# A change to a kernel

A Trainium2 kernel in Tile. Each change is traced through the code before it is run; then its result is given, and at the end why.

## The inputs

From the reference program:

~~~python
D_MODEL = 2048
BATCH = 1
SEQ = 512
DEPTH = 1
GRID_W = 64
CTX_LEN = 256
FOURIER_GROUPS = 4
FOURIER_GROUP_W = 128
FOURIER_W = FOURIER_GROUPS * FOURIER_GROUP_W
MLA_HEADS = 8
Q_RANK = 512
KV_RANK = 256
QK_NOPE = 128
QK_ROPE = 64
QK_HEAD = QK_NOPE + QK_ROPE
V_HEAD = 128
ROPE_THETA = 10000.0
AXIS_PAIRS = QK_ROPE // 4
Q_BLOCK = 128
CONV_W = 512
CONV_K = 3
N_BRANCH = 3
D_FF = ((8 * D_MODEL // 3 + 255) // 256) * 256
N_MOD = 6
RMS_EPS = 1e-6
OFF_F = 0
OFF_CQ = OFF_F + FOURIER_W
OFF_CKV = OFF_CQ + Q_RANK
OFF_KR = OFF_CKV + KV_RANK
OFF_CX = OFF_KR + QK_ROPE
OFF_CB = OFF_CX + CONV_W
OFF_CC = OFF_CB + CONV_W
OFF_G = OFF_CC + CONV_W
N_IN = OFF_G + N_BRANCH * D_MODEL
kernel_name = "hybrid_fourier_mla_shortconv_dit"
_first_inputs = setup_inputs
_narrow_inputs = setup_inputs
~~~

The reference program's inputs, by name, type and shape:

~~~text
x: float32 [1, 512, 2048]
c: float32 [1, 2048]
ctx: float32 [1, 256, 2048]
c_ctx: float32 [2048]
w_ada: float32 [1, 2048, 12288]
b_ada: float32 [1, 12288]
norm_mix: float32 [1, 2048]
norm_ffn: float32 [1, 2048]
w_in: float32 [1, 2048, 9024]
b_gate: float32 [1, 6144]
q_a_norm: float32 [1, 512]
kv_a_norm: float32 [1, 256]
w_uq: float32 [1, 512, 1536]
w_ukv: float32 [1, 256, 2048]
q_norm: float32 [1, 192]
k_norm: float32 [1, 192]
w_f_out: float32 [1, 512, 2048]
w_mla_out: float32 [1, 1024, 2048]
conv_w: float32 [1, 3, 512]
w_conv_out: float32 [1, 512, 2048]
w_out: float32 [1, 2048, 2048]
w_ffn_gate: float32 [1, 2048, 5632]
w_ffn_up: float32 [1, 2048, 5632]
w_ffn_down: float32 [1, 5632, 2048]
~~~

## The kernel

This version passes the check below.

~~~python
import math
from contextlib import ExitStack
import concourse.bass as bass
import concourse.tile as tile
from concourse import mybir
from concourse.masks import make_identity
from concourse._compat import with_exitstack
F32 = mybir.dt.float32
F32R = mybir.dt.float32r
BF16 = mybir.dt.bfloat16
AF = mybir.ActivationFunctionType
ALU = mybir.AluOpType
AX = mybir.AxisListType
PS = bass.MemoryType.PSUM
DR = bass.MemoryType.DRAM
P = 128
T = 512
D = 2048
KT = D // P
NCTX = 256
DFF = 5632
H = 8
NOPE = 128
ROPE = 64
KEYS = T + NCTX
OFF_CQ, OFF_CKV, OFF_CX, OFF_CB, OFF_CC, OFF_G = 512, 1024, 1344, 1856, 2368, 2880
EPS = 1e-6
@with_exitstack
def hybrid_block(ctx: ExitStack, tc: tile.TileContext, I, out):
    nc = tc.nc
    mul, add, sub = ALU.mult, ALU.add, ALU.subtract
    w_ada, w_in = I["w_ada"][0], I["w_in"][0]
    w_uq, w_ukv = I["w_uq"][0], I["w_ukv"][0]
    const = ctx.enter_context(tc.tile_pool(name="const", bufs=1))
    tmp = ctx.enter_context(tc.tile_pool(name="tmp", bufs=3))
    small = ctx.enter_context(tc.tile_pool(name="small", bufs=2))
    ypool = ctx.enter_context(tc.tile_pool(name="ypool", bufs=8))
    dram = ctx.enter_context(tc.tile_pool(name="dram", bufs=1, space=DR))
    def t2(name="t2"):
        return tmp.tile([P, 512], F32, tag="t2", name=name)
    def yt(name, dt):
        return ypool.tile([P, 2, 512], dt, tag="yt", name=name)
    def tk(t):
        return slice(t * P, (t + 1) * P)
    def split_load(src, a, n):
        raw = stage.tile([P, a, n], F32, tag="raw", name="raw")
        nc.sync.dma_start(raw, src)
        hi = stage.tile([P, a, n], F32R, tag="whi", name="whi")
        lo = stage.tile([P, a, n], F32R, tag="wlo", name="wlo")
        nc.scalar.copy(hi, raw)
        nc.vector.tensor_tensor(lo, raw, hi.bitcast(F32), op=sub)
        return hi, lo
    def wblk(w, k0, nk, c0, n):
        return split_load(w[k0 * P:(k0 + nk) * P, c0:c0 + n].rearrange("(k p) n -> p k n", p=P), nk, n)
    def mm3(ps, a, b, start, stop):
        nc.tensor.matmul(ps, a[0], b[0], start=start, stop=False)
        nc.tensor.matmul(ps, a[1], b[0], start=False, stop=False)
        nc.tensor.matmul(ps, a[0], b[1], start=False, stop=stop)
    def split_to(hi, lo, src):
        nc.scalar.copy(hi, src)
        nc.vector.tensor_tensor(lo, src, hi.bitcast(F32), op=sub)
    ident = const.tile([P, P], F32, name="ident")
    make_identity(nc, ident)
    ones = const.tile([P, P], F32, name="ones")
    nc.vector.memset(ones, 1.0)
    sel = const.tile([P, 2, P], F32R, name="sel")
    nc.gpsimd.memset(sel.bitcast(F32), 0.0)
    for i in range(2):
        nc.scalar.copy(sel[:, i, i:i + 1], ones[:, :1])
    mhalf = const.tile([P, 8], F32, name="mhalf")
    nc.vector.memset(mhalf, -0.5)
    cols = const.tile([P, P], F32, name="cols")
    cols2 = const.tile([P, P], F32, name="cols2")
    C_C, C_CC, C_NM, C_NF, C_BG, C_QA, C_KVA, C_QN, C_KN = 0, 16, 32, 48, 64, 112, 116, 118, 119
    C2_BA, C2_CW = 0, 96
    def rsq(dst, v):
        nc.gpsimd.tensor_tensor(dst, v, mhalf[:, :v.shape[-1]], op=ALU.pow)
    silc = const.tile([P, 32], F32, name="silc")
    modc = const.tile([P, 4, 16], F32, name="modc")
    a2 = const.tile([P, 16], F32, name="a2")
    AL = const.tile([P, KT, 2], F32, name="AL")
    SH = const.tile([P, KT, 2], F32, name="SH")
    gqk = const.tile([P, 1], F32, name="gqk")
    st_q = const.tile([P, 4], F32, name="st_q")
    rcq = const.tile([P, 4], F32, name="rcq")
    rcq2 = const.tile([P, 4], F32, name="rcq2")
    st_kv = const.tile([P, 6], F32, name="st_kv")
    rkv = const.tile([P, 6], F32, name="rkv")
    rkv2 = const.tile([P, 6], F32, name="rkv2")
    krss = const.tile([P, 6], F32, name="krss")
    krot = const.tile([P, 6, ROPE], F32, name="krot")
    spx = [dram.tile([P, 2, 512], F32, name=f"spx{i}") for i in range(8)]
    spa = [dram.tile([P, 512], F32, name=f"spa{i}") for i in range(KT)]
    spg = [dram.tile([P, 512], F32, name=f"spg{i}") for i in range(KT)]
    actx = ExitStack()
    actp = actx.enter_context(tc.tile_pool(name="act1", bufs=16, reuse_waits="tile"))
    stage = actx.enter_context(tc.tile_pool(name="stage1", bufs=3, reuse_waits="tile"))
    sx = ExitStack()
    spool = sx.enter_context(tc.tile_pool(name="spool", bufs=6, reuse_waits="tile"))
    rx = ExitStack()
    rawpool = rx.enter_context(tc.tile_pool(name="rawpool", bufs=5, side="right", reuse_waits="tile"))
    psx = ExitStack()
    psp = psx.enter_context(tc.tile_pool(name="ps0", bufs=5, space=PS, reuse_waits="tile"))
    def bank(tag, name, bufs):
        return psp.tile([P, 512], F32, tag=tag, name=name, bufs=bufs)
    def act(name, dt):
        return actp.tile([P, 2, 512], dt, tag="act", name=name)
    order = ExitStack()
    order.enter_context(tc.manual_schedule(engines={mybir.EngineType.SP}))
    xs = small.tile([P, 4, 2], F32, name="xs", bufs=1)
    xT = [yt(f"xT{i}", F32) for i in range(8)]
    def load_tok(src, nt, half, ss, poolf):
        r = []
        for t in range(nt):
            x = poolf()
            nc.sync.dma_start(x, src[t * P:(t + 1) * P, half * 1024:(half + 1) * 1024])
            r.append(x)
        tok_stats(r, half, ss)
        return r
    def tok_stats(r, half, ss):
        for t, x in enumerate(r):
            junk = tmp.tile([P, 1024], BF16, tag="junk", name="junk", bufs=1)
            nc.scalar.activation(junk, x, AF.Square, accum_out=ss[:, t, half:half + 1])
    xr_ = [load_tok(I["x"][0], 4, 0, xs, lambda: spool.tile([P, 1024], F32, tag="s", name="xtok")),
           load_tok(I["x"][0], 4, 1, xs, lambda: actp.tile([P, 1024], F32, tag="act", name="xtok"))]
    rows = t2("rows")
    rows2 = t2("rows2")
    def load_rows(dst, r0, ap, n):
        (nc.scalar if dst is rows else nc.gpsimd).dma_start(dst[r0:r0 + n, :P], ap)
    load_rows(rows, C_C, I["c"].rearrange("o (k p) -> (o k) p", p=P), 16)
    load_rows(rows, C_CC, I["c_ctx"].rearrange("(k p) -> k p", p=P), 16)
    load_rows(rows, C_NM, I["norm_mix"].rearrange("o (k p) -> (o k) p", p=P), 16)
    load_rows(rows, C_NF, I["norm_ffn"].rearrange("o (k p) -> (o k) p", p=P), 16)
    load_rows(rows, C_BG, I["b_gate"].rearrange("o (k p) -> (o k) p", p=P), 48)
    load_rows(rows, C_QA, I["q_a_norm"].rearrange("o (k p) -> (o k) p", p=P), 4)
    load_rows(rows, C_KVA, I["kv_a_norm"].rearrange("o (k p) -> (o k) p", p=P), 2)
    load_rows(rows, C_QN, I["q_norm"][:, :NOPE], 1)
    load_rows(rows, C_KN, I["k_norm"][:, :NOPE], 1)
    load_rows(rows2, C2_BA, I["b_ada"].rearrange("o (k p) -> (o k) p", p=P), 96)
    load_rows(rows2, C2_CW, I["conv_w"][0].rearrange("w (k p) -> (w k) p", p=P), 12)
    def x_tr(half):
        r = xr_[half]
        for k in range(8):
            kt = half * 8 + k
            pt = bank("tp", "ptx", 2)
            for t in range(4):
                nc.tensor.transpose(pt[:, t * P:(t + 1) * P], r[t][:, k * P:(k + 1) * P], ident)
            if half == 0 or k % 2 == 0:
                nc.vector.tensor_copy(xT[kt // 2][:, kt % 2], pt)
            else:
                nc.scalar.copy(xT[kt // 2][:, kt % 2], pt)
    x_tr(0)
    pt = bank("tp", "pt", 2)
    nc.tensor.transpose(pt[:, :120], rows[:120, :P], ident[:120, :120])
    nc.vector.tensor_copy(cols[:, :120], pt[:, :120])
    pt = bank("tp", "pt", 2)
    nc.tensor.transpose(pt[:, :108], rows2[:108, :P], ident[:108, :108])
    nc.vector.tensor_copy(cols2[:, :108], pt[:, :108])
    nc.scalar.activation(silc, cols[:, :32], AF.Silu)
    nc.vector.tensor_tensor(gqk, cols[:, C_QN:C_QN + 1], cols[:, C_KN:C_KN + 1], op=mul)
    cst = [actp.tile([P, 8, P], F32R, tag="act", name=f"cst{i}") for i in range(2)]
    for i in range(2):
        nc.gpsimd.memset(cst[i].bitcast(F32), 0.0)
        for l in range(2):
            s = silc[:, 16 * l + 8 * i:16 * l + 8 * i + 8]
            nc.scalar.copy(cst[i][:, :, 2 * l], s)
            nc.vector.tensor_tensor(cst[i][:, :, 2 * l + 1], s, cst[i][:, :, 2 * l].bitcast(F32), op=sub)
    x_tr(1)
    def bcast_rows(dst, rs, n):
        pt = bank("tp", "ptb", 2)
        for t in range(n):
            dg = small.tile([P, P], F32, tag="dg", name="dg", bufs=2)
            nc.vector.tensor_scalar(dg, ident, rs[:, t:t + 1], None, op0=mul)
            nc.tensor.matmul(pt[:, t * P:(t + 1) * P], ones, dg, start=True, stop=True)
        nc.vector.tensor_copy(dst, pt[:, :n * P])
    def row_rstd(ss, n, width):
        ms = small.tile([P, 8], F32, tag="ms", name="ms")
        nc.vector.tensor_tensor(ms[:, :n], ss[:, :, 0], ss[:, :, 1], op=add)
        nc.vector.tensor_scalar(ms[:, :n], ms[:, :n], 1.0 / width, EPS, op0=mul, op1=add)
        rs = small.tile([P, 8], F32, tag="rs", name="rs")
        rsq(rs[:, :n], ms[:, :n])
        return rs
    rbc = spool.tile([P, 512], F32, tag="rbc", name="rbc", bufs=1)
    bcast_rows(rbc, row_rstd(xs, 4, D), 4)
    hh = [None] * 8
    hl = [None] * 8
    hch = [None] * 4
    hcl = [None] * 4
    rbc_c = spool.tile([P, NCTX], F32, tag="rbcc", name="rbc_c", bufs=1)
    POOL_UNITS = (0, 2, 4)
    fps = [bank("ps", f"fps{t}", 5) for t in range(4)]
    fq = []
    def f_step(n=1):
        for _ in range(n):
            if fq:
                c, j, t, fw = fq.pop(0)
                mm3(fps[t], (hh[c][:, j, tk(t)], hl[c][:, j, tk(t)]), fw,
                    c == 0 and j == 0, c == 7 and j == 1)
    for c in range(8):
        gv = bank("gv", "gv", 1) if c % 2 else bank("ps", "gv", 5)
        late = []
        for k2 in range(8):
            if k2 % 2:
                raw = stage.tile([P, 2, 2, 256], F32, tag="raw", name="raws")
            else:
                raw = rawpool.tile([P, 2, 2, 256], F32, tag="raws", name="raws", bufs=4)
            for s in range(2):
                nc.sync.dma_start(raw[:, :, s], w_ada[k2 * 256:(k2 + 1) * 256, s * D + c * 256:s * D + (c + 1) * 256]
                                  .rearrange("(k p) n -> p k n", p=P))
            rf = raw.rearrange("p k s n -> p k (s n)")
            hi = stage.tile([P, 2, 512], F32R, tag="whi", name="whi")
            lo = stage.tile([P, 2, 512], F32R, tag="wlo", name="wlo")
            nc.scalar.copy(hi, rf)
            eng = nc.gpsimd if k2 in POOL_UNITS else nc.vector
            eng.tensor_tensor(lo, rf, hi.bitcast(F32), op=sub)
            for j in range(2):
                kt = 2 * k2 + j
                nc.tensor.matmul(gv, cst[kt // 8][:, kt % 8], hi[:, j], start=kt == 0, stop=False)
            late.append((k2, lo))
            f_step()
            if len(late) > 1 or k2 == 7:
                for u, lo in late:
                    for j in range(2):
                        kt = 2 * u + j
                        nc.tensor.matmul(gv, cst[kt // 8][:, kt % 8], lo[:, j], start=False, stop=kt == KT - 1)
                late = []
        g4 = t2("g4")
        nc.vector.tensor_copy(g4[:4], gv[:4])
        pt = bank("tp", "ptg", 2)
        for j in range(4):
            nc.tensor.transpose(pt[:, 4 * j:4 * j + 4], g4[:4, j * P:(j + 1) * P], ident[:4, :4])
        gs = small.tile([P, 4, 2, 2], F32, tag="gs", name="gs")
        nc.vector.tensor_copy(gs.rearrange("p a b c -> p (a b c)"), pt[:, :16])
        g2 = small.tile([P, 4, 2], F32, tag="g2", name="g2")
        nc.vector.tensor_tensor(g2, gs[:, :, :, 0], gs[:, :, :, 1], op=add)
        for l in range(2):
            nc.vector.tensor_tensor(SH[:, 2 * c:2 * c + 2, l], g2[:, 0:2, l],
                                    cols2[:, C2_BA + 2 * c:C2_BA + 2 * c + 2], op=add)
            nc.vector.tensor_tensor(g2[:, 2:4, l], g2[:, 2:4, l],
                                    cols2[:, C2_BA + 16 + 2 * c:C2_BA + 16 + 2 * c + 2], op=add)
            nc.vector.scalar_tensor_tensor(AL[:, 2 * c:2 * c + 2, l], g2[:, 2:4, l], 1.0,
                                           cols[:, C_NM + 2 * c:C_NM + 2 * c + 2], op0=add, op1=mul)
        hh[c] = act(f"hh{c}", F32R)
        hl[c] = act(f"hl{c}", F32R)
        for j in range(2):
            kt = 2 * c + j
            u = t2("u")
            nc.vector.scalar_tensor_tensor(u, xT[c][:, j], AL[:, kt, 0:1], rbc, op0=mul, op1=mul)
            nc.scalar.activation(hh[c][:, j], u, AF.Identity, bias=SH[:, kt, 0:1])
            nc.vector.scalar_tensor_tensor(hl[c][:, j], u, SH[:, kt, 0:1], hh[c][:, j].bitcast(F32), op0=add, op1=sub)
        rawf = stage.tile([P, 2, 512], F32, tag="raw", name="rawf")
        nc.sync.dma_start(rawf, w_in[2 * c * P:2 * (c + 1) * P, 0:512].rearrange("(k p) n -> p k n", p=P))
        for j in range(2):
            fhi = rawpool.tile([P, 512], F32R, tag="fhi", name="fhi", bufs=3)
            flo = rawpool.tile([P, 512], F32R, tag="flo", name="flo", bufs=3)
            split_to(fhi, flo, rawf[:, j])
            fq += [(c, j, t, (fhi, flo)) for t in range(4)]
    f_step(8)
    Fh = [spool.tile([P, 2, 512], F32R, tag="s", name=f"Fh{i}") for i in range(2)]
    Fl = [spool.tile([P, 2, 512], F32R, tag="s", name=f"Fl{i}") for i in range(2)]
    for t in range(4):
        split_to(Fh[t // 2][:, t % 2], Fl[t // 2][:, t % 2], fps[t])
    def hk(kt, sl=slice(None)):
        return hh[kt // 2][:, kt % 2, sl], hl[kt // 2][:, kt % 2, sl]
    mod_steps = []
    mod_acc = [None]
    def mod_step(b, kt):
        raw = stage.tile([P, 1024], F32, tag="raw", name="raw")
        nc.sync.dma_start(raw, w_ada[kt * P:(kt + 1) * P, 2 * D + b * 1024:2 * D + (b + 1) * 1024])
        if kt == 0:
            mod_acc[0] = apool.tile([P, 1024], F32, tag="macc", name="macc", bufs=1)
            nc.vector.tensor_scalar(mod_acc[0], raw, silc[:, 0:1], None, op0=mul)
        else:
            nc.vector.scalar_tensor_tensor(mod_acc[0], raw, silc[:, kt:kt + 1], mod_acc[0], op0=mul, op1=add)
        if kt == KT - 1:
            acc = mod_acc[0]
            pt = bank("tp", "ptm", 2)
            hi = stage.tile([P, 2, 512], F32R, tag="whi", name="mhi")
            lo = stage.tile([P, 2, 512], F32R, tag="wlo", name="mlo")
            split_to(hi, lo, acc.rearrange("p (a n) -> p a n", a=2))
            for i in range(2):
                nc.tensor.matmul(pt, sel[:, i], hi[:, i], start=i == 0, stop=False)
                nc.tensor.matmul(pt, sel[:, i], lo[:, i], start=False, stop=i == 1)
            r2 = t2("r2")
            nc.vector.tensor_copy(r2[:2], pt[:2])
            pc = bank("tp", "ptn", 2)
            for j in range(4):
                nc.tensor.transpose(pc[:, 2 * j:2 * j + 2], r2[:2, tk(j)], ident[:2, :2])
            m, k0 = b // 2, (b % 2) * 8
            nc.vector.tensor_tensor(modc[:, m, k0:k0 + 8].rearrange("p (i j) -> p j i", i=2),
                                    pc[:, :8].rearrange("p (j i) -> p j i", i=2),
                                    cols2[:, C2_BA + 32 + b * 8:C2_BA + 40 + b * 8].rearrange("p (i j) -> p j i", i=2), op=add)
    for b in range(8):
        for kt in range(KT):
            mod_steps.append((b, kt))
    def mods(n=1):
        for _ in range(n):
            if mod_steps:
                mod_step(*mod_steps.pop(0))
    rx.close()
    cqx = ExitStack()
    cqp = cqx.enter_context(tc.tile_pool(name="cqp", bufs=4, side="right", reuse_waits="tile"))
    cqr = [spool.tile([P, 2, 512], F32, tag="s", name=f"cqr{i}") for i in range(2)]
    ctok = [[None, None], [None, None]]
    cqps = [bank("ps", f"cqp{t}", 5) for t in range(4)]
    for k2 in range(8):
        w = wblk(w_in, 2 * k2, 2, OFF_CQ, 512)
        nc.sync.dma_start(spx[k2], xT[k2])
        if 2 <= k2 < 6:
            i, t = (k2 - 2) // 2, k2 % 2
            ctok[i][t] = ypool.tile([P, 1024], F32, tag="yt", name="ctok")
            nc.sync.dma_start(ctok[i][t], I["ctx"][0][tk(t), i * 1024:(i + 1) * 1024])
        for j in range(2):
            kt = 2 * k2 + j
            for t in range(4):
                mm3(cqps[t], hk(kt, tk(t)), (w[0][:, j], w[1][:, j]), kt == 0, kt == KT - 1)
    for t in range(4):
        junk = tmp.tile([P, 1024], BF16, tag="junk", name="junk", bufs=1)
        nc.scalar.activation(junk[:, :512], cqps[t], AF.Square, accum_out=st_q[:, t:t + 1])
        nc.vector.tensor_copy(cqr[t // 2][:, t % 2], cqps[t])
    nc.vector.tensor_scalar(st_q, st_q, 1.0 / 512, EPS, op0=mul, op1=add)
    rsq(rcq, st_q)
    nc.vector.scalar_tensor_tensor(rcq2, rcq, 1.0 / 192, rcq, op0=mul, op1=mul)
    cqT = [[cqp.tile([P, 512], F32R, tag="cq3", name=f"cqT{j}{s}", bufs=8) for s in range(2)] for j in range(4)]
    for j in range(4):
        g = cols[:, C_QA + j:C_QA + j + 1]
        pt = bank("tp", "ptq", 2)
        for t in range(4):
            nc.tensor.transpose(pt[:, tk(t)], cqr[t // 2][:, t % 2, j * P:(j + 1) * P], ident)
        nc.scalar.activation(cqT[j][0], pt, AF.Copy, scale=g)
        nc.vector.scalar_tensor_tensor(cqT[j][1], pt, g, cqT[j][0].bitcast(F32), op0=mul, op1=sub)
    order.close()
    cs = small.tile([P, 2, 2], F32, name="cs", bufs=1)
    for half in range(2):
        tok_stats(ctok[half], half, cs)
    bcast_rows(rbc_c, row_rstd(cs, 2, D), 2)
    for q in range(4):
        hch[q] = ypool.tile([P, 4, NCTX], F32R, tag="yt", name=f"hch{q}")
        hcl[q] = ypool.tile([P, 4, NCTX], F32R, tag="yt", name=f"hcl{q}")
        for j2 in range(2):
            pt = bank("tp", "ptc", 2)
            for j in range(2):
                for t in range(2):
                    k = (4 * q + 2 * j2 + j) % 8
                    nc.tensor.transpose(pt[:, j * 256 + t * P:j * 256 + (t + 1) * P], ctok[q // 2][t][:, tk(k)], ident)
            for j in range(2):
                kt = 4 * q + 2 * j2 + j
                hj = hch[q][:, 2 * j2 + j]
                u = t2("uc")
                nc.vector.scalar_tensor_tensor(u[:, :NCTX], pt[:, j * 256:j * 256 + 256], AL[:, kt, 1:2], rbc_c, op0=mul, op1=mul)
                nc.scalar.activation(hj, u[:, :NCTX], AF.Identity, bias=SH[:, kt, 1:2])
                nc.vector.scalar_tensor_tensor(hcl[q][:, 2 * j2 + j], u[:, :NCTX], SH[:, kt, 1:2], hj.bitcast(F32),
                                               op0=add, op1=sub)
    kvp = [bank("ps", f"kvp{t}", 5) for t in range(5)] + [bank("gv", "kvp5", 1)]
    for k2 in range(8):
        w = wblk(w_in, 2 * k2, 2, OFF_CKV, 320)
        for j in range(2):
            kt = 2 * k2 + j
            ww = (w[0][:, j], w[1][:, j])
            for t in range(6):
                lhs = hk(kt, tk(t)) if t < 4 else (hch[kt // 4][:, kt % 4, tk(t - 4)], hcl[kt // 4][:, kt % 4, tk(t - 4)])
                mm3(kvp[t][:, :320], lhs, ww, kt == 0, kt == KT - 1)
    kvr = [spool.tile([P, 3, 320], F32, tag="s", name=f"kvr{i}") for i in range(2)]
    for t in range(6):
        junk = tmp.tile([P, 1024], BF16, tag="junk", name="junk", bufs=1)
        nc.scalar.activation(junk[:, :256], kvp[t][:, :256], AF.Square, accum_out=st_kv[:, t:t + 1])
        nc.scalar.activation(junk[:, :64], kvp[t][:, 256:320], AF.Square, accum_out=krss[:, t:t + 1])
        nc.vector.tensor_copy(kvr[t // 3][:, t % 3], kvp[t][:, :320])
    psx.close()
    psx = ExitStack()
    psp = psx.enter_context(tc.tile_pool(name="ps1", bufs=6, space=PS, reuse_waits="tile"))
    gx = ExitStack()
    gpool = gx.enter_context(tc.tile_pool(name="gpool", bufs=8, side="right", reuse_waits="tile"))
    nc.vector.tensor_scalar(st_kv, st_kv, 1.0 / 256, EPS, op0=mul, op1=add)
    rsq(rkv, st_kv)
    nc.vector.scalar_tensor_tensor(rkv2, rkv, 1.0 / 192, rkv, op0=mul, op1=mul)
    nc.vector.tensor_scalar(krss, krss, 1.0 / 192, EPS, op0=mul, op1=add)
    def rope_tables(pool, gain, name):
        cs = t2("rcs")[:, :256].rearrange("p (t s f) -> p t s f", t=4, s=2)
        nc.sync.dma_start(cs, I["rope"].rearrange("(t p) (s f) -> p t s f", p=P, s=2))
        gb = const.tile([P, ROPE], F32, name="gb" + name)
        nc.sync.dma_start(gb, gain[0, NOPE:].partition_broadcast(P))
        C = pool.tile([P, 4, ROPE], F32, tag="C" + name, name="C" + name, bufs=1)
        S = pool.tile([P, 4, ROPE], F32, tag="S" + name, name="S" + name, bufs=1)
        g1 = gb[:, 0:32].unsqueeze(1).broadcast_to([P, 4, 32])
        g2 = gb[:, 32:64].unsqueeze(1).broadcast_to([P, 4, 32])
        nc.vector.tensor_tensor(C[:, :, :32], cs[:, :, 0], g1, op=mul)
        nc.vector.tensor_tensor(C[:, :, 32:], cs[:, :, 0], g2, op=mul)
        nc.vector.scalar_tensor_tensor(S[:, :, :32], cs[:, :, 1], -1.0, g2, op0=mul, op1=mul)
        nc.vector.tensor_tensor(S[:, :, 32:], cs[:, :, 1], g1, op=mul)
        return C, S, gb
    Ck, Sk, gk = rope_tables(gpool, I["k_norm"], "k")
    for t in range(6):
        kr = kvr[t // 3][:, t % 3, 256:320]
        if t < 4:
            a = small.tile([P, 2, ROPE], F32, tag="ra", name="ra")
            b = small.tile([P, 2, ROPE], F32, tag="rb", name="rb")
            nc.vector.tensor_tensor(a[:, 0], kr, Ck[:, t], op=mul)
            nc.vector.tensor_tensor(b[:, 0, :32], kr[:, 32:], Sk[:, t, :32], op=mul)
            nc.vector.tensor_tensor(b[:, 0, 32:], kr[:, :32], Sk[:, t, 32:], op=mul)
            nc.vector.tensor_tensor(krot[:, t], a[:, 0], b[:, 0], op=add)
        else:
            nc.vector.tensor_tensor(krot[:, t], kr, gk, op=mul)
    ckvT = [[cqp.tile([P, KEYS], F32R, tag="cq2", name=f"ckvT{j}{s}", bufs=4) for s in range(2)] for j in range(2)]
    for j in range(2):
        g = cols[:, C_KVA + j:C_KVA + j + 1]
        for (t0, nt) in ((0, 4), (4, 2)):
            pt = bank("tp", "ptk", 2)
            for t in range(t0, t0 + nt):
                nc.tensor.transpose(pt[:, tk(t - t0)], kvr[t // 3][:, t % 3, j * P:(j + 1) * P], ident)
            dst = slice(t0 * P, (t0 + nt) * P)
            nc.scalar.activation(ckvT[j][0][:, dst], pt[:, :nt * P], AF.Copy, scale=g)
            nc.vector.scalar_tensor_tensor(ckvT[j][1][:, dst], pt[:, :nt * P], g, ckvT[j][0][:, dst].bitcast(F32),
                                           op0=mul, op1=sub)
    TH = T // 2 + 2
    G = [ypool.tile([P, 2, 2, TH], F32R, tag="yt", name=f"G{g}") for g in range(4)]
    for tr in range(2):
        gp = [bank("ps", f"gp{g}", 6) for g in range(4)]
        for u in range(2):
            w = split_load(I["dft_t"][tr, u * 256:(u + 1) * 256].rearrange("(k p) n -> p k n", p=P), 2, TH)
            for j in range(2):
                t = 2 * u + j
                for g in range(4):
                    gsl = tk(g)
                    mm3(gp[g][:, :TH], (Fh[u][:, j, gsl], Fl[u][:, j, gsl]), (w[0][:, j], w[1][:, j]), t == 0, t == 3)
        for g in range(4):
            split_to(G[g][:, 0, tr], G[g][:, 1, tr], gp[g][:, :TH])
    dc = split_load(I["dft_c"].rearrange("s p n -> p s n"), 2, P)
    fTh = [yt(f"fTh{i}", F32R) for i in range(2)]
    fTl = [yt(f"fTl{i}", F32R) for i in range(2)]
    for g in range(4):
        pa = bank("ps", "pa", 6)
        pb = bank("ps", "pb", 6)
        mm3(pa[:, :TH], (dc[0][:, 0], dc[1][:, 0]), (G[g][:, 0, 0], G[g][:, 1, 0]), True, True)
        mm3(pb[:, :TH], (dc[0][:, 1], dc[1][:, 1]), (G[g][:, 0, 1], G[g][:, 1, 1]), True, True)
        sa = t2("sa")
        f = t2("f")
        nc.scalar.copy(sa[:, :257], pa[:, :257])
        nc.vector.tensor_tensor(f[:, :257], sa[:, :257], pb[:, :257], op=sub)
        nc.vector.tensor_tensor(f[:, 257:512], sa[:, 255:0:-1], pb[:, 255:0:-1], op=add)
        split_to(fTh[g // 2][:, g % 2], fTl[g // 2][:, g % 2], f)
    gx.close()
    sx.close()
    ax = ExitStack()
    apool = ax.enter_context(tc.tile_pool(name="apool", bufs=2, side="right", reuse_waits="tile"))
    def proj_pair(w, c0, nkt, rhs, name, side=0):
        pp = [bank("ps", name, 6) for _ in range(2)]
        for k0 in range(0, nkt, 4):
            ww = wblk(w, k0, 4, c0, 256)
            mods(side)
            for k in range(4):
                kt = k0 + k
                for n in range(2):
                    mm3(pp[n], (ww[0][:, k, tk(n)], ww[1][:, k, tk(n)]), rhs(kt), kt == 0, kt == nkt - 1)
        return pp
    vTh = [yt(f"vTh{i}", F32R) for i in range(2)]
    vTl = [yt(f"vTl{i}", F32R) for i in range(2)]
    for i in range(2):
        cc = proj_pair(w_in, OFF_CC + 256 * i, KT, hk, "pcc", 1)
        cx = proj_pair(w_in, OFF_CX + 256 * i, KT, hk, "pcx", 1)
        ys = []
        for n in range(2):
            ct = 2 * i + n
            wv = [cols2[:, C2_CW + 4 * k + ct:C2_CW + 4 * k + ct + 1] for k in range(3)]
            uu = apool.tile([P, 512], F32, tag="cu", name="cu", bufs=2)
            yy = apool.tile([P, 512], F32, tag="cy", name="cy", bufs=2)
            nc.scalar.copy(uu, cc[n])
            nc.vector.tensor_tensor(uu, uu, cx[n], op=mul)
            nc.scalar.activation(yy, uu, AF.Copy, scale=wv[1])
            nc.vector.scalar_tensor_tensor(yy[:, 1:], uu[:, :511], wv[0], yy[:, 1:], op0=mul, op1=add)
            nc.vector.scalar_tensor_tensor(yy[:, :511], uu[:, 1:], wv[2], yy[:, :511], op0=mul, op1=add)
            ys.append(yy)
        cb = proj_pair(w_in, OFF_CB + 256 * i, KT, hk, "pcb", 1)
        for n in range(2):
            nc.vector.tensor_tensor(ys[n], ys[n], cb[n], op=mul)
            split_to(vTh[i][:, n], vTl[i][:, n], ys[n])
    def fk(kt):
        return fTh[kt // 2][:, kt % 2], fTl[kt // 2][:, kt % 2]
    def vk(kt):
        return vTh[kt // 2][:, kt % 2], vTl[kt // 2][:, kt % 2]
    def gate(b, j, n, pp):
        s = apool.tile([P, 512], F32, tag="sg", name="sg", bufs=4)
        nc.scalar.activation(s, pp, AF.Sigmoid, bias=cols[:, C_BG + b * 16 + 2 * j + n:C_BG + b * 16 + 2 * j + n + 1])
        return s
    for j in range(8):
        c0 = 256 * j
        g0 = proj_pair(w_in, OFF_G + c0, KT, hk, "pg0", 1)
        s0 = [gate(0, j, n, g0[n]) for n in range(2)]
        yf = proj_pair(I["w_f_out"][0], c0, 4, fk, "pyf", 1)
        for n in range(2):
            nc.vector.tensor_tensor(s0[n], s0[n], yf[n], op=mul)
        g2_ = proj_pair(w_in, OFF_G + 2 * D + c0, KT, hk, "pg2", 1)
        s2 = [gate(2, j, n, g2_[n]) for n in range(2)]
        yc = proj_pair(I["w_conv_out"][0], c0, 4, vk, "pyc")
        for n in range(2):
            nc.vector.tensor_tensor(s2[n], s2[n], yc[n], op=mul)
            nc.gpsimd.tensor_tensor(s0[n], s0[n], s2[n], op=add)
            nc.sync.dma_start(spa[2 * j + n], s0[n])
        g1 = proj_pair(w_in, OFF_G + D + c0, KT, hk, "pg1", 1)
        for n in range(2):
            s1 = gate(1, j, n, g1[n])
            nc.sync.dma_start(spg[2 * j + n], s1)
    mods(200)
    ax.close()
    actx.close()
    psx.close()
    bx = ExitStack()
    bpool = bx.enter_context(tc.tile_pool(name="bpool", bufs=4, reuse_waits="tile"))
    stage = bx.enter_context(tc.tile_pool(name="stageb", bufs=2, reuse_waits="tile"))
    rpool = bx.enter_context(tc.tile_pool(name="rpool", bufs=2, side="right", reuse_waits="tile"))
    psx = ExitStack()
    psp = psx.enter_context(tc.tile_pool(name="ps2", bufs=2, space=PS, reuse_waits="tile"))
    Cq, Sq, _ = rope_tables(rpool, I["q_norm"], "q")
    heads = {}
    def prep(hp):
        kT = [bpool.tile([P, 3, KEYS], F32R, tag="kT", name=f"kT{s}") for s in range(2)]
        vv = [[bpool.tile([P, 3, 2, P], F32R, tag="vh", name=f"vh{u}"),
               ypool.tile([P, 3, 2, P], F32R, tag="yt", name=f"vl{u}")] for u in range(2)]
        qT = [bpool.tile([P, 3, 512], F32R, tag="qT", name=f"qT{s}") for s in range(2)]
        sq = small.tile([P, 4, 2], F32, tag="sq", name="sq")
        qsc = small.tile([P, 4, 2], F32, tag="qsc", name="qsc")
        heads[hp] = (qT, kT, vv, qsc, yt(f"at{hp}", F32))
        W = {}
        def kv_mm(t):
            if t == 0:
                W["kv"] = wblk(w_ukv, 0, 2, hp * 512, 512)
            kvw = W["kv"]
            ps = bank("mm", "kvps", 2)
            for kt in range(2):
                mm3(ps, (ckvT[kt][0][:, tk(t)], ckvT[kt][1][:, tk(t)]), (kvw[0][:, kt], kvw[1][:, kt]), kt == 0, kt == 1)
            p3 = ps.rearrange("p (h s d) -> p h s d", h=2, s=2)
            ss = small.tile([P, 2], F32, tag="kss", name="kss")
            junk = tmp.tile([P, 1024], BF16, tag="junk", name="junk", bufs=1)
            for h in range(2):
                nc.scalar.activation(junk[:, :P], p3[:, h, 0], AF.Square, accum_out=ss[:, h:h + 1])
            nc.vector.tensor_scalar(ss, ss, rkv2[:, t:t + 1], krss[:, t:t + 1], op0=mul, op1=add)
            rk = small.tile([P, 2], F32, tag="rk", name="rk")
            rsq(rk, ss)
            vh, vl = vv[t // 3][0][:, t % 3], vv[t // 3][1][:, t % 3]
            nc.scalar.activation(vh, p3[:, :, 1], AF.Copy, scale=rkv[:, t:t + 1])
            nc.vector.scalar_tensor_tensor(vl, p3[:, :, 1], rkv[:, t:t + 1], vh.bitcast(F32), op0=mul, op1=sub)
            kn = small.tile([P, 2], F32, tag="kn", name="kn")
            nc.vector.tensor_scalar(kn, rk, rkv[:, t:t + 1], None, op0=mul)
            ks = t2("ks")
            for h in range(2):
                nc.scalar.activation(ks[:, tk(h)], p3[:, h, 0], AF.Copy, scale=kn[:, h:h + 1])
                nc.vector.tensor_scalar(ks[:, 256 + 64 * h:320 + 64 * h], krot[:, t], rk[:, h:h + 1], None, op0=mul)
            return ks
        def kv_tr(t, ks):
            pt = bank("tp", "ptk", 2)
            for i in range(3):
                nc.tensor.transpose(pt[:, tk(i)], ks[:, tk(i)], ident)
            pn = pt[:, :256].rearrange("p (a b) -> p a b", a=2)
            kh, kl = kT[0][:, :2, tk(t)], kT[1][:, :2, tk(t)]
            nc.scalar.activation(kh, pn, AF.Copy, scale=gqk)
            nc.vector.scalar_tensor_tensor(kl, pn, gqk, kh.bitcast(F32), op0=mul, op1=sub)
            split_to(kT[0][:, 2, tk(t)], kT[1][:, 2, tk(t)], pt[:, 256:384])
        def q_mm(t):
            if t == 0:
                W["q"] = [wblk(w_uq, 2 * i, 2, hp * 384, 384) for i in range(2)]
            ps = bank("mm", "qps", 2)
            for kt in range(4):
                w = W["q"][kt // 2]
                mm3(ps[:, :384], (cqT[kt][0][:, tk(t)], cqT[kt][1][:, tk(t)]), (w[0][:, kt % 2], w[1][:, kt % 2]), kt == 0, kt == 3)
            p3 = ps[:, :384].rearrange("p (h d) -> p h d", h=2)
            junk = tmp.tile([P, 1024], BF16, tag="junk", name="junk", bufs=1)
            for h in range(2):
                nc.scalar.activation(junk[:, :192], p3[:, h], AF.Square, accum_out=sq[:, t, h:h + 1])
            qs = t2("qs")
            nc.scalar.copy(qs[:, :256].rearrange("p (h d) -> p h d", h=2), p3[:, :, :NOPE])
            ra = small.tile([P, 2, ROPE], F32, tag="ra", name="ra")
            rb = small.tile([P, 2, ROPE], F32, tag="rb", name="rb")
            x1, x2 = p3[:, :, 128:160], p3[:, :, 160:192]
            nc.vector.tensor_tensor(ra, p3[:, :, 128:192], Cq[:, t].unsqueeze(1).broadcast_to([P, 2, ROPE]), op=mul)
            nc.vector.tensor_tensor(rb[:, :, :32], x2, Sq[:, t, :32].unsqueeze(1).broadcast_to([P, 2, 32]), op=mul)
            nc.vector.tensor_tensor(rb[:, :, 32:], x1, Sq[:, t, 32:].unsqueeze(1).broadcast_to([P, 2, 32]), op=mul)
            nc.vector.tensor_tensor(qs[:, 256:384].rearrange("p (h d) -> p h d", h=2), ra, rb, op=add)
            return qs
        def q_tr(t, qs):
            pt = bank("tp", "ptq", 2)
            for i in range(3):
                nc.tensor.transpose(pt[:, tk(i)], qs[:, tk(i)], ident)
            split_to(qT[0][:, :, tk(t)], qT[1][:, :, tk(t)], pt[:, :384].rearrange("p (a b) -> p a b", a=3))
            if t == 3:
                for u in range(4):
                    nc.vector.tensor_scalar(sq[:, u], sq[:, u], rcq2[:, u:u + 1], EPS, op0=mul, op1=add)
                rsq(qsc.rearrange("p a b -> p (a b)"), sq.rearrange("p a b -> p (a b)"))
                for u in range(4):
                    nc.vector.tensor_scalar(qsc[:, u], qsc[:, u], rcq[:, u:u + 1], 192.0 ** -0.5, op0=mul, op1=mul)
        prev = None
        for mmf, trf, n in ((kv_mm, kv_tr, 6), (q_mm, q_tr, 4)):
            for t in range(n):
                r = mmf(t)
                if prev is not None:
                    prev[0](*prev[1:])
                prev = (trf, t, r)
                yield
        prev[0](*prev[1:])
        yield
    def scores(i):
        hp, h, qt = i // 8, i // 4 % 2, i % 4
        qT, kT, vv, qsc, at = heads[hp]
        sc = psp.tile([P, 2, 512], F32, tag="sc", name="sc", bufs=2)
        r = slice(64 * h, 64 * h + 64)
        for half in range(2):
            ksl = slice(384 * half, 384 * half + 384)
            o = sc[:, half, :384]
            mm3(o, (qT[0][:, h, tk(qt)], qT[1][:, h, tk(qt)]), (kT[0][:, h, ksl], kT[1][:, h, ksl]), True, False)
            mm3(o, (qT[0][r, 2, tk(qt)], qT[1][r, 2, tk(qt)]), (kT[0][r, 2, ksl], kT[1][r, 2, ksl]), False, True)
        s3 = sc[:, :, :384]
        mx = small.tile([P, 1], F32, tag="mx", name="mx")
        nc.vector.reduce_max(mx, s3, axis=AX.XY)
        nb = small.tile([P, 1], F32, tag="nb", name="nb")
        nc.vector.tensor_scalar(nb, mx, qsc[:, qt, h:h + 1], -1.0, op0=mul, op1=mul)
        pr = rpool.tile([P, 2, 384], F32, tag="pr", name="pr")
        sm = small.tile([P, 1], F32, tag="sm", name="sm")
        nc.scalar.activation(pr, s3, AF.Exp, bias=nb, scale=qsc[:, qt, h:h + 1], accum_out=sm)
        ri = small.tile([P, 1], F32, tag="ri", name="ri")
        nc.vector.reciprocal(ri, sm)
        nc.vector.tensor_scalar(pr, pr, ri, None, op0=mul)
        return pr
    def transp(i, pr, PT):
        for half in range(2):
            pt = bank("tp", "ptp", 2)
            for b in range(3):
                nc.tensor.transpose(pt[:, tk(b)], pr[:, half, tk(b)], ident)
            p3t = pt[:, :384].rearrange("p (a b) -> p a b", a=3)
            split_to(PT[half][0][:, :, tk(i % 2)], PT[half][1][:, :, tk(i % 2)], p3t)
    def weigh(i, PT):
        hp, h, qp = i // 8, i // 4 % 2, i % 4 // 2
        vv, at = heads[hp][2], heads[hp][4]
        av = bank("mm", "avps", 2)
        for kt in range(6):
            v = vv[kt // 3]
            mm3(av[:, :256], (v[0][:, kt % 3, h], v[1][:, kt % 3, h]), (PT[kt // 3][0][:, kt % 3], PT[kt // 3][1][:, kt % 3]),
                kt == 0, kt == 5)
        nc.scalar.copy(at[:, h, 256 * qp:256 * qp + 256], av[:, :256])
    if True:
        for _ in prep(0):
            pass
        NI = 4 * H
        nxt = iter(())
        PTs = {}
        prs = {0: scores(0)}
        for i in range(NI):
            if i % 8 == 0 and i // 8 + 1 < H // 2:
                nxt = prep(i // 8 + 1)
            if i % 2 == 0:
                PTs[i // 2] = [[rpool.tile([P, 3, 256], F32R, tag=f"PT{s}", name=f"PT{s}", bufs=3) for s in range(2)]
                               for _ in range(2)]
            if i + 1 < NI:
                prs[i + 1] = scores(i + 1)
            if i % 2 == 0 and i > 0:
                weigh(i - 1, PTs.pop(i // 2 - 1))
            next(nxt, None)
            transp(i, prs.pop(i), PTs[i // 2])
            if i % 8 in (0, 1, 3, 5):
                next(nxt, None)
        weigh(NI - 1, PTs.pop(NI // 2 - 1))
    psx.close()
    bx.close()
    cqx.close()
    act2x = ExitStack()
    actp = act2x.enter_context(tc.tile_pool(name="act2", bufs=16, reuse_waits="tile"))
    stage = act2x.enter_context(tc.tile_pool(name="stage2", bufs=3, reuse_waits="tile"))
    ex = ExitStack()
    ep = ex.enter_context(tc.tile_pool(name="ep1", bufs=2, side="right", reuse_waits="tile"))
    psx = ExitStack()
    psp = psx.enter_context(tc.tile_pool(name="ps3", bufs=6, space=PS, reuse_waits="tile"))
    ath, atl = [], []
    for hp in range(H // 2):
        ath.append(ep.tile([P, 2, 512], F32R, tag="ath", name=f"ath{hp}", bufs=4))
        atl.append(ep.tile([P, 2, 512], F32R, tag="atl", name=f"atl{hp}", bufs=4))
        for h in range(2):
            split_to(ath[hp][:, h], atl[hp][:, h], heads[hp][4][:, h])
    def ak(kt):
        return ath[kt // 2][:, kt % 2], atl[kt // 2][:, kt % 2]
    mh, ml = [], []
    for j in range(8):
        mh.append(act(f"mh{j}", F32R))
        ml.append(act(f"ml{j}", F32R))
        ld = []
        for n in range(2):
            g = ep.tile([P, 512], F32, tag="lg", name="lg", bufs=4)
            a = ep.tile([P, 512], F32, tag="la", name="la", bufs=4)
            nc.sync.dma_start(g, spg[2 * j + n])
            nc.sync.dma_start(a, spa[2 * j + n])
            ld.append((g, a))
        ym = proj_pair(I["w_mla_out"][0], 256 * j, 8, ak, "pym")
        for n in range(2):
            g, a = ld[n]
            nc.vector.tensor_tensor(g, g, ym[n], op=mul)
            nc.gpsimd.tensor_tensor(a, a, g, op=add)
            split_to(mh[j][:, n], ml[j][:, n], a)
    def mk(kt):
        return mh[kt // 2][:, kt % 2], ml[kt // 2][:, kt % 2]
    ex.close()
    ex = ExitStack()
    ep = ex.enter_context(tc.tile_pool(name="ep2", bufs=2, side="right", reuse_waits="tile"))
    xn = [None] * 8
    xa = [None] * 8
    sqa = ep.tile([P, 512], F32, tag="sqa", name="sqa", bufs=1)
    nc.vector.scalar_tensor_tensor(a2, modc[:, 2], 1.0, cols[:, C_NF:C_NF + 16], op0=add, op1=mul)
    pms = bank("tp", "pms", 2)
    def sumsq(s, start, stop):
        for t in range(4):
            nc.tensor.matmul(pms[:, t:t + 1], s[:, tk(t)], ones[:, :1], start=start and t == 0, stop=stop and t == 3)
    for j in range(8):
        xr = ep.tile([P, 2, 512], F32, tag="xr", name="xr", bufs=2)
        nc.sync.dma_start(xr, spx[j])
        po = proj_pair(I["w_out"][0], 256 * j, KT, mk, "pwo")
        xn[j] = yt(f"xn{j}", F32)
        xa[j] = ep.tile([P, 2, 512], F32, tag="xa", name=f"xa{j}", bufs=8)
        if j == 7:
            sumsq(sqa, True, False)
        for n in range(2):
            kt = 2 * j + n
            nc.vector.scalar_tensor_tensor(xn[j][:, n], po[n], modc[:, 0, kt:kt + 1], xr[:, n], op0=mul, op1=add)
            if kt == 0:
                nc.scalar.activation(sqa, xn[j][:, n], AF.Square)
            else:
                s = t2("sq2")
                nc.scalar.activation(s, xn[j][:, n], AF.Square)
                if j < 7:
                    nc.gpsimd.tensor_tensor(sqa, sqa, s, op=add)
                else:
                    sumsq(s, False, n == 1)
        for n in range(2):
            nc.scalar.activation(xa[j][:, n], xn[j][:, n], AF.Copy, scale=a2[:, 2 * j + n:2 * j + n + 1])
    ms = small.tile([P, 8], F32, tag="ms", name="ms")
    nc.vector.tensor_scalar(ms[:, :4], pms[:, :4], 1.0 / D, EPS, op0=mul, op1=add)
    rs = small.tile([P, 8], F32, tag="rs", name="rs")
    rsq(rs[:, :4], ms[:, :4])
    rb2 = bank("tp", "ptb", 2)
    for t in range(4):
        dg = ep.tile([P, P], F32, tag="dg2", name="dg2", bufs=4)
        nc.vector.tensor_scalar(dg, ident, rs[:, t:t + 1], None, op0=mul)
        nc.tensor.matmul(rb2[:, tk(t)], ones, dg, start=True, stop=True)
    h2h, h2l = [], []
    for c in range(8):
        h2h.append(act(f"h2h{c}", F32R))
        h2l.append(act(f"h2l{c}", F32R))
        for j in range(2):
            kt = 2 * c + j
            u = t2("u2")
            nc.vector.tensor_tensor(u, xa[c][:, j], rb2, op=mul)
            nc.scalar.activation(h2h[c][:, j], u, AF.Identity, bias=modc[:, 1, kt:kt + 1])
            nc.vector.scalar_tensor_tensor(h2l[c][:, j], u, modc[:, 1, kt:kt + 1], h2h[c][:, j].bitcast(F32), op0=add, op1=sub)
    def h2k(kt):
        return h2h[kt // 2][:, kt % 2], h2l[kt // 2][:, kt % 2]
    ex.close()
    ep = act2x.enter_context(tc.tile_pool(name="ep3", bufs=2, side="right", reuse_waits="tile"))
    def gate_up(c):
        r = []
        for i in range(2):
            n0 = c * 512 + i * 256
            pg = proj_pair(I["w_ffn_gate"][0], n0, KT, h2k, "pfg")
            sg = []
            for n in range(2):
                s = ep.tile([P, 512], F32, tag="sg", name="sgf", bufs=4)
                nc.scalar.activation(s, pg[n], AF.Silu)
                sg.append(s)
            pu = proj_pair(I["w_ffn_up"][0], n0, KT, h2k, "pfu")
            for n in range(2):
                nc.vector.tensor_tensor(sg[n], sg[n], pu[n], op=mul)
                ah = ep.tile([P, 512], F32R, tag="fah", name="fah", bufs=8)
                al = ep.tile([P, 512], F32R, tag="fal", name="fal", bufs=8)
                split_to(ah, al, sg[n])
                r.append((ah, al))
        return r
    def down(c, a, last):
        for j in range(8):
            pp = [bank("ps", "pfd", 6) for _ in range(2)]
            ww = wblk(I["w_ffn_down"][0], 4 * c, 4, 256 * j, 256)
            for k in range(4):
                for n in range(2):
                    mm3(pp[n], (ww[0][:, k, tk(n)], ww[1][:, k, tk(n)]), a[k], k == 0, k == 3)
            for n in range(2):
                kt = 2 * j + n
                nc.vector.scalar_tensor_tensor(xn[j][:, n], pp[n], modc[:, 3, kt:kt + 1], xn[j][:, n], op0=mul, op1=add)
            if last:
                ot = ep.tile([P, 4, 256], F32, tag="ot", name="ot", bufs=2)
                for t2_ in range(2):
                    pt = bank("tp", "pto", 2)
                    for q in range(2):
                        for n in range(2):
                            nc.tensor.transpose(pt[:, q * 256 + n * P:q * 256 + (n + 1) * P],
                                                xn[j][:, n, tk(2 * t2_ + q)], ident)
                    dst = ot[:, 2 * t2_:2 * t2_ + 2].rearrange("p a b -> p (a b)")
                    if t2_ == 0:
                        nc.vector.tensor_copy(dst, pt)
                    else:
                        nc.scalar.copy(dst, pt)
                nc.sync.dma_start(out[:, 256 * j:256 * j + 256].rearrange("(t p) d -> p t d", p=P), ot)
    NCH = DFF // 512
    prev = gate_up(0)
    for c in range(1, NCH):
        cur = gate_up(c)
        down(c - 1, prev, False)
        prev = cur
    down(NCH - 1, prev, True)
    psx.close()
    act2x.close()
_INS = ["x", "c", "ctx", "c_ctx", "w_ada", "b_ada", "norm_mix", "norm_ffn", "w_in", "b_gate", "q_a_norm", "kv_a_norm",
        "w_uq", "w_ukv", "q_norm", "k_norm", "w_f_out", "w_mla_out", "conv_w", "w_conv_out", "w_out",
        "w_ffn_gate", "w_ffn_up", "w_ffn_down"]
def _tables():
    import numpy as np
    t = np.arange(T)
    inv = (np.float32(10000.0) ** (-np.arange(16, dtype=np.float32) / np.float32(16))).astype(np.float32)
    ang = np.concatenate([(t // 64)[:, None].astype(np.float32) * inv, (t % 64)[:, None].astype(np.float32) * inv], axis=1)
    rope = np.concatenate([np.cos(ang), np.sin(ang)], axis=1).astype(np.float32)
    a = 2 * np.pi * ((t[:, None] * np.arange(T // 2 + 2)[None]) % T) / T
    dft_t = np.stack([np.cos(a), np.sin(a)]).astype(np.float32)
    n = np.arange(P)
    b = 2 * np.pi * ((n[:, None] * n[None]) % P) / P
    dft_c = (np.stack([np.cos(b), np.sin(b)]) / math.sqrt(T * P)).astype(np.float32)
    return {"rope": rope, "dft_t": dft_t, "dft_c": dft_c}
def kernel(**inputs):
    import numpy as _np
    import concourse.bacc as _bacc
    import concourse.tile as _tile
    from concourse import mybir as _mybir
    from concourse.bass_utils import run_bass_kernel_spmd as _run
    nc = _bacc.Bacc("TRN2", target_bir_lowering=False, num_devices=1)
    arrays, aps = {}, {}
    given = {n: inputs[n] for n in _INS}
    given.update(_tables())
    for name, v in given.items():
        a = _np.ascontiguousarray(v)
        arrays[f"in_{name}_dram"] = a
        aps[name] = nc.dram_tensor(f"in_{name}_dram", a.shape, _mybir.dt.from_np(a.dtype), kind="ExternalInput").ap()
    o = nc.dram_tensor("out_0_dram", (T, D), _mybir.dt.from_np(_np.dtype("float32")), kind="ExternalOutput").ap()
    with _tile.TileContext(nc, schedule_with_timeline_sim=True) as tc:
        hybrid_block(tc, aps, o)
    r = _run(nc, [arrays], core_ids=[0])
    return r.results[0]["out_0_dram"].reshape(1, T, D)
~~~

## The check

Each version is built for the chip and then run in the instruction-level simulator with its race detector on. The run must end, and the outputs must be finite and agree with the reference within bounds. A version can fail by a data race, a semaphore race, a deadlock, NaN or inf, wrong values, a read of memory that it has not written, or a refusal by the build. The simulator fills memory that was never written with NaN and refuses most reads of bytes that still belong to an earlier tile. Tile gives a tile its slot at its first write; tiles of one tag take their slots in the order in which the code first writes them, while other ready work may be reordered; a deadlock over slots is found when the kernel is built. The race detector takes semaphore waits and drains, with what follows from them, as order. Queue order serves between TensorE's matmuls and transposes, except in the row-tile case below; on another engine it does not order a compute instruction's write after an earlier compute instruction's read, whatever the distance. It also counts as data races, when nothing orders them, two engines on one PSUM bank and 32-partition quadrant, reads included; two matmuls from different row tiles of one tiling mode into one bank and quadrant; and two Pool instructions in which different Q7 cores both read or both write the same 16 partitions, the cores being counted from each operand's start partition. A wait on an engine's compute instruction covers its earlier compute instructions. Most reads of SBUF or PSUM bytes last written under another tensor's name are refused, padding included.

## Change 1, to the kernel above

~~~diff
--- before.py
+++ after.py
@@ -63,10 +63,6 @@
     make_identity(nc, ident)
     ones = const.tile([P, P], F32, name="ones")
     nc.vector.memset(ones, 1.0)
-    sel = const.tile([P, 2, P], F32R, name="sel")
-    nc.gpsimd.memset(sel.bitcast(F32), 0.0)
-    for i in range(2):
-        nc.scalar.copy(sel[:, i, i:i + 1], ones[:, :1])
     mhalf = const.tile([P, 8], F32, name="mhalf")
     nc.vector.memset(mhalf, -0.5)
     cols = const.tile([P, P], F32, name="cols")
@@ -441,8 +437,13 @@
         split_to(fTh[g // 2][:, g % 2], fTl[g // 2][:, g % 2], f)
     gx.close()
     sx.close()
+    kv0p = cqx.enter_context(tc.tile_pool(name="kv0p", bufs=2, side="right", reuse_waits="tile"))
     ax = ExitStack()
     apool = ax.enter_context(tc.tile_pool(name="apool", bufs=2, side="right", reuse_waits="tile"))
+    sel = apool.tile([P, 2, P], F32R, tag="sel", bufs=1, name="sel")
+    nc.gpsimd.memset(sel.bitcast(F32), 0.0)
+    for i in range(2):
+        nc.scalar.copy(sel[:, i, i:i + 1], ones[:, :1])
     def proj_pair(w, c0, nkt, rhs, name, side=0):
         pp = [bank("ps", name, 6) for _ in range(2)]
         for k0 in range(0, nkt, 4):
@@ -501,6 +502,10 @@
             s1 = gate(1, j, n, g1[n])
             nc.sync.dma_start(spg[2 * j + n], s1)
     mods(200)
+    raw = stage.tile([P, 2, 512], F32, tag="raw", name="raw")
+    nc.sync.dma_start(raw, w_ukv[:, :512].rearrange("(k p) n -> p k n", p=P))
+    kv0 = [kv0p.tile([P, 2, 512], F32R, tag="kv0", name=f"kv0{s}", bufs=2) for s in range(2)]
+    split_to(kv0[0], kv0[1], raw)
     ax.close()
     actx.close()
     psx.close()
@@ -511,19 +516,20 @@
     psx = ExitStack()
     psp = psx.enter_context(tc.tile_pool(name="ps2", bufs=2, space=PS, reuse_waits="tile"))
     Cq, Sq, _ = rope_tables(rpool, I["q_norm"], "q")
-    heads = {}
+    heads, attn = {}, []
     def prep(hp):
         kT = [bpool.tile([P, 3, KEYS], F32R, tag="kT", name=f"kT{s}") for s in range(2)]
         vv = [[bpool.tile([P, 3, 2, P], F32R, tag="vh", name=f"vh{u}"),
-               ypool.tile([P, 3, 2, P], F32R, tag="yt", name=f"vl{u}")] for u in range(2)]
+               kv0p.tile([P, 3, 2, P], F32R, tag="kv0", name=f"vl{u}", bufs=2) if hp == H // 2 - 1
+               else ypool.tile([P, 3, 2, P], F32R, tag="yt", name=f"vl{u}")] for u in range(2)]
         qT = [bpool.tile([P, 3, 512], F32R, tag="qT", name=f"qT{s}") for s in range(2)]
         sq = small.tile([P, 4, 2], F32, tag="sq", name="sq")
         qsc = small.tile([P, 4, 2], F32, tag="qsc", name="qsc")
-        heads[hp] = (qT, kT, vv, qsc, yt(f"at{hp}", F32))
+        heads[hp] = (qT, kT, vv, qsc)
         W = {}
         def kv_mm(t):
             if t == 0:
-                W["kv"] = wblk(w_ukv, 0, 2, hp * 512, 512)
+                W["kv"] = kv0 if hp == 0 else wblk(w_ukv, 0, 2, hp * 512, 512)
             kvw = W["kv"]
             ps = bank("mm", "kvps", 2)
             for kt in range(2):
@@ -533,18 +539,18 @@
             junk = tmp.tile([P, 1024], BF16, tag="junk", name="junk", bufs=1)
             for h in range(2):
                 nc.scalar.activation(junk[:, :P], p3[:, h, 0], AF.Square, accum_out=ss[:, h:h + 1])
-            nc.vector.tensor_scalar(ss, ss, rkv2[:, t:t + 1], krss[:, t:t + 1], op0=mul, op1=add)
+            nc.gpsimd.tensor_scalar(ss, ss, rkv2[:, t:t + 1], krss[:, t:t + 1], op0=mul, op1=add)
             rk = small.tile([P, 2], F32, tag="rk", name="rk")
             rsq(rk, ss)
             vh, vl = vv[t // 3][0][:, t % 3], vv[t // 3][1][:, t % 3]
             nc.scalar.activation(vh, p3[:, :, 1], AF.Copy, scale=rkv[:, t:t + 1])
             nc.vector.scalar_tensor_tensor(vl, p3[:, :, 1], rkv[:, t:t + 1], vh.bitcast(F32), op0=mul, op1=sub)
             kn = small.tile([P, 2], F32, tag="kn", name="kn")
-            nc.vector.tensor_scalar(kn, rk, rkv[:, t:t + 1], None, op0=mul)
+            nc.gpsimd.tensor_scalar(kn, rk, rkv[:, t:t + 1], None, op0=mul)
             ks = t2("ks")
             for h in range(2):
                 nc.scalar.activation(ks[:, tk(h)], p3[:, h, 0], AF.Copy, scale=kn[:, h:h + 1])
-                nc.vector.tensor_scalar(ks[:, 256 + 64 * h:320 + 64 * h], krot[:, t], rk[:, h:h + 1], None, op0=mul)
+                nc.gpsimd.tensor_scalar(ks[:, 256 + 64 * h:320 + 64 * h], krot[:, t], rk[:, h:h + 1], None, op0=mul)
             return ks
         def kv_tr(t, ks):
             pt = bank("tp", "ptk", 2)
@@ -599,7 +605,7 @@
         yield
     def scores(i):
         hp, h, qt = i // 8, i // 4 % 2, i % 4
-        qT, kT, vv, qsc, at = heads[hp]
+        qT, kT, vv, qsc = heads[hp]
         sc = psp.tile([P, 2, 512], F32, tag="sc", name="sc", bufs=2)
         r = slice(64 * h, 64 * h + 64)
         for half in range(2):
@@ -628,13 +634,16 @@
             split_to(PT[half][0][:, :, tk(i % 2)], PT[half][1][:, :, tk(i % 2)], p3t)
     def weigh(i, PT):
         hp, h, qp = i // 8, i // 4 % 2, i % 4 // 2
-        vv, at = heads[hp][2], heads[hp][4]
+        vv = heads[hp][2]
+        if hp == len(attn):
+            attn.append((yt(f"ath{hp}", F32R), yt(f"atl{hp}", F32R)))
         av = bank("mm", "avps", 2)
         for kt in range(6):
             v = vv[kt // 3]
             mm3(av[:, :256], (v[0][:, kt % 3, h], v[1][:, kt % 3, h]), (PT[kt // 3][0][:, kt % 3], PT[kt // 3][1][:, kt % 3]),
                 kt == 0, kt == 5)
-        nc.scalar.copy(at[:, h, 256 * qp:256 * qp + 256], av[:, :256])
+        o = slice(256 * qp, 256 * qp + 256)
+        split_to(attn[hp][0][:, h, o], attn[hp][1][:, h, o], av[:, :256])
     if True:
         for _ in prep(0):
             pass
@@ -652,9 +661,9 @@
                 prs[i + 1] = scores(i + 1)
             if i % 2 == 0 and i > 0:
                 weigh(i - 1, PTs.pop(i // 2 - 1))
+            transp(i, prs.pop(i), PTs[i // 2])
             next(nxt, None)
-            transp(i, prs.pop(i), PTs[i // 2])
-            if i % 8 in (0, 1, 3, 5):
+            if i % 8 in (1,3,5,6):
                 next(nxt, None)
         weigh(NI - 1, PTs.pop(NI // 2 - 1))
     psx.close()
@@ -667,14 +676,8 @@
     ep = ex.enter_context(tc.tile_pool(name="ep1", bufs=2, side="right", reuse_waits="tile"))
     psx = ExitStack()
     psp = psx.enter_context(tc.tile_pool(name="ps3", bufs=6, space=PS, reuse_waits="tile"))
-    ath, atl = [], []
-    for hp in range(H // 2):
-        ath.append(ep.tile([P, 2, 512], F32R, tag="ath", name=f"ath{hp}", bufs=4))
-        atl.append(ep.tile([P, 2, 512], F32R, tag="atl", name=f"atl{hp}", bufs=4))
-        for h in range(2):
-            split_to(ath[hp][:, h], atl[hp][:, h], heads[hp][4][:, h])
     def ak(kt):
-        return ath[kt // 2][:, kt % 2], atl[kt // 2][:, kt % 2]
+        return attn[kt // 2][0][:, kt % 2], attn[kt // 2][1][:, kt % 2]
     mh, ml = [], []
     for j in range(8):
         mh.append(act(f"mh{j}", F32R))
~~~

### Trace

1. The hunks in order.
- `sel` leaves `const`. It returns in `apool` under tag `sel`, bufs 1, with the same memset and copies.
- `kv0p` opens on `cqx`, right side, two slots of tag `kv0`.
- After `mods(200)` a `stage` raw tile takes `w_ukv[:, :512]`, and `kv0` gets its split.
- `heads` drops `at`; the `vl` pair of hp 3 moves to `kv0p`; hp 0 uses `kv0` as its weights.
- Three `tensor_scalar` calls in `kv_mm` move from Vector to Pool.
- `weigh` creates `attn` pairs from tag `yt` and splits `av` straight into them.
- `transp` goes before the first `next`; the extra `next` moves from (0,1,3,5) to (1,3,5,6).
- `ath`/`atl` in `ep1` vanish; `ak` reads `attn`.

2. Is `sel` read before it exists? Its reader is `mod_step`, reached only through `mods`, which is called in `proj_pair` and once after the loops. The new block sits before `def proj_pair`. The memset covers both [P,128] planes, and the copies put 1.0 at columns 0 and 1. `ax.close()` comes after `mods(200)`, so the last use is inside the pool.

3. Pool nesting on the right side. `gx.close()` precedes `kv0p`, so the stack is cqp, kv0p, apool. `ax.close()` removes apool, rpool is pushed by `bx` and popped by `bx.close()`, then `cqx.close()` pops kv0p and cqp. Always last in, first out.

4. Space is tight, so bytes per partition follow.
- const without sel: ident, ones, cols, cols2 2048; krot 1536; the two gb tiles 512; silc, AL, SH 384; modc 256; a2 64; mhalf 32; eight tiny tiles at 32 each 256. Sum 5088.
- tmp: 3×2048 + 2048 = 8192. small: 4032. ypool: 33024. Fixed sum: 50336.
- Projection phase: act1 65536, stage1 36864, cqp 16384+12288 = 28672, kv0p 8192, apool 4096+4096+4096+8192+1024 = 21504. Total 211104.
- Attention phase: cqp 28672, kv0p 8192, bpool 36864+12288+24576 = 73728, stageb 24576, rpool 2048+6144+18432 = 26624. Total 212128.

The limit is 224 − 16, about 208 KiB, or about 212,800. The version before reached 51360+65536+36864+27648 (spool)+28672+2048 (gpool) = 212128 while gpool and spool were both open, by the same count. The new peak equals that sum and fits.

5. The `kv0` data. `w_ukv` has 256 rows, so `(k p) n` gives k=2 and raw is [P,2,512], 4096 bytes, the `raw` slot size. `split_to` fills both tiles whole. `kv_mm` for hp 0 reads `kvw[0][:, kt]` with kt 0 and 1 and all 512 columns. That is what `wblk(w_ukv, 0, 2, 0, 512)` delivered. `raw` is read before `actx.close()` in code order.

6. Slots of `kv0`. Two tiles fill both. The `vl` tiles of hp 3, 3072 bytes each, need them free. The last reads of `kv0` are the matmuls of `kv_mm(5)` in prep(0), which is drained before the head loop. prep(3) starts at i=16. No waiting ring forms, and `weigh` reads only `v[1][:, kt % 3, h]`, all of it written by t = 0..5.

7. Slots of `yt`, eight of them: can the eight `attn` tiles starve?
- i=0: vl of hp 0 holds 2; vl10 makes 3.
- i=2: `weigh(1)` writes ath0, atl0 (5), then `kv_mm(3)` writes vl11 (6).
- i=8: `weigh(7)` frees hp 0's pair before the first `next`, leaving 4; vl20 makes 5.
- i=10: `weigh(9)` takes two (7), and the fourth `next` writes vl21 (8).
- i=16: `weigh(15)` frees hp 1's pair (6); prep(3) takes none.
- i=18: ath2, atl2 (8).
- i=24: `weigh(23)` frees vl2x (6). i=26: ath3, atl3 (8).

It reaches exactly eight with no request beyond. Slots come from a free pool, so the long-lived tiles do not block a rotation. `xn0` is first written after a `w_out` projection that needs every `mh`, hence every read of `attn`, so it waits on nothing behind itself.

8. Generator timing. prep has ten yields in the loops and one after the final `prev[0]`, eleven resumes. `scores(8)` is emitted at i=7 before that trip's `next`. Resumes through i=6: seven plain plus extras at 1, 3, 5, 6, eleven in all. So `q_tr(3)`, which writes the last `qT` columns and `qsc`, is emitted just before `scores(8)`. The same count holds for 15→16 and 23→24. The twelfth returns None.

9. Other rings under the new order. `PT` has 3 slots per tag and 2 tiles per pair; `weigh(i-1)` still precedes `transp(i)`, whose writes need only those. `pr` holds i and i+1, two slots. `vh` of hp+2 is first written after `weigh(8hp+7)`. A `t2` tile `ks` lives from one `mmf` to the following `trf`, at most two of three slots. PSUM remains 2+2+4 banks.

10. Pool operands. `ss`, `rkv2`, `krss`, `rk`, `rkv`, `kn`, `krot` and `ks` are all SBUF, none PSUM, fp32, with pointer scalars of one dtype. All start at partition 0, so each Q7 core stays on its own 16 partitions. `ss` passes ScalarE → Pool → Pool (`rsq`) and `kn` passes Pool → ScalarE; Tile tracks these and emits the waits. `ks[:, 256+64h:...]` is disjoint from ScalarE's `ks[:, tk(h)]`, and `kv_tr` reads 384 columns, all written. The Trainium skill does not say that Pool refuses such a `tensor_scalar`.

11. `weigh` output. i = 1, 3, 5, 7 give (h, qp) = (0,0), (0,1), (1,0), (1,1), covering [2,512]. `hp == len(attn)` holds only at the first call of each hp. ScalarE and VectorE both read `av`'s bank, but VectorE needs `hi` from ScalarE's copy, so they are ordered; only one Vector input is PSUM. `mm3` in the MLA projection gets the hi and lo that the deleted block made from an intermediate fp32 copy. `ak(kt)` maps kt//2 to hp and kt%2 to h. No other `heads[...][4]` remains, and `scores` unpacks four.

12. Weighing. The riskiest access is the first write of `ath3`/`atl3` into a full `yt` ring; `kv0p.tile(...) if hp == H // 2 - 1` and `weigh(23)` running before `weigh(25)` close it. The next risk is the attention-phase space, which equals a peak already accepted. The remaining doubt is builder treatment of the Pool `tensor_scalar` forms. The forecast is that the version passes.

Verdict before the run: it passes the check (chance of passing: 90 in 100).

### Result

The version passed the check.

## Why change 1 passed

A near version read memory that it had not written, or went out of bounds:

~~~text
RuntimeError: Attempt to read data for sbuf tensor qsc_8008 (id: 1224) accessed memory that's uninitialized
~~~

From that version to this one:

~~~diff
--- before.py
+++ after.py
@@ -540,5 +540,5 @@
             for h in range(2):
                 nc.scalar.activation(junk[:, :P], p3[:, h, 0], AF.Square, accum_out=ss[:, h:h + 1])
-            nc.vector.tensor_scalar(ss, ss, rkv2[:, t:t + 1], krss[:, t:t + 1], op0=mul, op1=add)
+            nc.gpsimd.tensor_scalar(ss, ss, rkv2[:, t:t + 1], krss[:, t:t + 1], op0=mul, op1=add)
             rk = small.tile([P, 2], F32, tag="rk", name="rk")
             rsq(rk, ss)
@@ -547,9 +547,9 @@
             nc.vector.scalar_tensor_tensor(vl, p3[:, :, 1], rkv[:, t:t + 1], vh.bitcast(F32), op0=mul, op1=sub)
             kn = small.tile([P, 2], F32, tag="kn", name="kn")
-            nc.vector.tensor_scalar(kn, rk, rkv[:, t:t + 1], None, op0=mul)
+            nc.gpsimd.tensor_scalar(kn, rk, rkv[:, t:t + 1], None, op0=mul)
             ks = t2("ks")
             for h in range(2):
                 nc.scalar.activation(ks[:, tk(h)], p3[:, h, 0], AF.Copy, scale=kn[:, h:h + 1])
-                nc.vector.tensor_scalar(ks[:, 256 + 64 * h:320 + 64 * h], krot[:, t], rk[:, h:h + 1], None, op0=mul)
+                nc.gpsimd.tensor_scalar(ks[:, 256 + 64 * h:320 + 64 * h], krot[:, t], rk[:, h:h + 1], None, op0=mul)
             return ks
         def kv_tr(t, ks):
@@ -658,5 +658,4 @@
                 PTs[i // 2] = [[rpool.tile([P, 3, 256], F32R, tag=f"PT{s}", name=f"PT{s}", bufs=3) for s in range(2)]
                                for _ in range(2)]
-            next(nxt, None)
             if i + 1 < NI:
                 prs[i + 1] = scores(i + 1)
@@ -664,5 +663,6 @@
                 weigh(i - 1, PTs.pop(i // 2 - 1))
             transp(i, prs.pop(i), PTs[i // 2])
-            if i % 8 in (1,4,7):
+            next(nxt, None)
+            if i % 8 in (1,3,5,6):
                 next(nxt, None)
         weigh(NI - 1, PTs.pop(NI // 2 - 1))
~~~

The easiest place to break is the head loop. `scores(8)` is emitted in trip 7 and reads `qsc` for pair 1, which `prep(1)` writes only in `q_tr(3)`. `prep` yields ten times in its loops, and that last `prev[0](*prev[1:])` runs on the eleventh resume.

The passing version calls `next` once per trip after `transp`, plus once where `i % 8 in (1,3,5,6)`. Trips 0 to 6 give 7 + 4 = 11 resumes, so `qsc` is written before trip 7 calls `scores(8)`. The same count holds for `scores(16)` and `scores(24)`.

The near version has `next(nxt, None)` before `scores` and an extra where `i % 8 in (1,4,7)`. Before `scores(8)` that gives 8 plain resumes and 2 extras, 10 in all. The third extra, in trip 7, comes after `scores(8)`. The tenth resume stops after `q_mm(3)` and `q_tr(2)`, so the `nb` computation reads a `qsc` that nothing has written. The message names `qsc_8008` as uninitialized. It does not name the reader; that it belongs to `scores(8)` is likely.

The deciding rule is that Tile derives dependencies from the accesses already emitted, so a write emitted later cannot protect this read; the message fits this but does not state it.

The trace in hindsight. The forecast was right. Step 8 decided it: "seven plain plus extras at 1, 3, 5, 6, eleven in all" recounts correctly, and it places the `qsc` write before `scores(8)`. The near version's ten resumes show how thin that margin is. 

The pass settles, for the checker, the doubt in step 10 about `nc.gpsimd.tensor_scalar` with pointer scalars, the full `yt` ring of step 7, and the 212128-byte attention phase of step 4. None of this is shown on a chip. Step 12 ranked the `yt` ring as the riskiest access, though step 8 had already closed the resume count.

To carry over. When a change moves or re-times `next` calls on a generator that emits instructions, count the resumes before each first consumer, including the resume after the last loop yield, and compare that with the one that writes the consumer's operands.
